# A change to a kernel

A Trainium2 kernel in Tile. Each change is traced through the code before it is run; then its result is given, and at the end why.

## The inputs

From the reference program:

~~~python
D_MODEL = 1024
BATCH = 1
SEQ = 256
DEPTH = 2
CHUNK = 64
Q_BLOCK = 128
HEAD_DIM = 64
FOX_HEADS = 8
FOX_DIM = FOX_HEADS * HEAD_DIM
GLA_HEADS = 4
GLA_DK = 64
GLA_DV = 128
GLA_QK = GLA_HEADS * GLA_DK
GLA_V = GLA_HEADS * GLA_DV
GLA_RANK = 16
GLA_TAU = 16.0
MIX_WIDTH = FOX_DIM + GLA_V
IN_COLS = 3 * FOX_DIM + FOX_HEADS + 2 * GLA_QK + 2 * GLA_V + GLA_RANK
S5_GROUP = 16
S5_GROUPS = D_MODEL // S5_GROUP
S5_STATE = 64
D_FF = 2816
N_EXPERTS = 8
TOP_K = 2
EXPERT_FF = 2816
N_EVEN = (DEPTH + 1) // 2
N_ODD = DEPTH // 2
EPS = 1e-6
DEPTH_2 = 1
CTX_LEN = 256
GRID_W = 64
N_MOD = 6
DA_HEADS = 8
DA_QK = 64
DA_V = 2 * DA_QK
DA_QK_COLS = DA_HEADS * 2 * DA_QK
DA_WIDTH = DA_HEADS * DA_V
ROPE_THETA = 10000.0
ROPE_FREQS = DA_QK // 4
RW_HEADS = 16
RW_HEAD = 64
RW_WIDTH = RW_HEADS * RW_HEAD
RW_W_LORA = 64
RW_A_LORA = 64
RW_G_LORA = 128
RW_SHIFT_CH = 3 * RW_WIDTH + RW_W_LORA + RW_A_LORA + RW_G_LORA
RW_LN_EPS = 64e-5
L2_EPS = 1e-12
N_BRANCH = 2
PEER_HEADS = 8
def setup_inputs(seed=0):
    out = dict(first_inputs(seed))
    for name, value in second_inputs(seed + 1).items():
        if name != "x":
            out[name + "_2"] = value
    return out
def setup_inputs(seed=0):
    import zlib
    import numpy as np
    out = dict(_drawn_inputs(seed))
    spreads = {}
    factors = {'e_gla_b2': 7.483,
     'e_gla_norm': 3.203,
     'o_norm_mix': 4.398,
     'o_mod_mix_b': 3.004,
     'o_lam_re': 64.0,
     'o_b_re': 2.898,
     'o_c_im': 2.9,
     'b_mod_2': 2.897,
     'norm1_g_2': 4.469,
     'q_norm_g_2': 8.0,
     'k_norm_g_2': 8.0,
     'diff_out_g_2': 39.144,
     'rw_w_up_2': 22.558,
     'rw_a_up_2': 4.417,
     'rw_ln_g_2': 55.464,
     'rw_ln_b_2': 64.0,
     'norm2_g_2': 23.744,
     'diff_lambda_2': 2.7,
     'rw_k_a_2': 2.767}
    for name, (base, spread) in spreads.items():
        noise = np.random.default_rng([zlib.crc32(name.encode()), seed]).standard_normal(out[name].shape)
        drawn = base * np.exp(spread * noise) if base else spread * noise
        out[name] = jnp.asarray(drawn.astype(out[name].dtype))
    for name, factor in factors.items():
        out[name] = (out[name] * factor).astype(out[name].dtype)
    return out
~~~

## The kernel

This version passes the check below. Parts that the changes do not touch are left out, as marked.

~~~python
import math
from contextlib import ExitStack
import numpy as np
import concourse.bass as bass
import concourse.tile as tile
from concourse import mybir
F32, F32R = mybir.dt.float32, mybir.dt.float32r
U32 = mybir.dt.uint32
I32 = mybir.dt.int32
AF = mybir.ActivationFunctionType
OP = mybir.AluOpType
AX = mybir.AxisListType
PSUM, DRAM = bass.MemoryType.PSUM, bass.MemoryType.DRAM
T = 256
# ... lines 15 to 33 left out
assert all((n > 64) == (s0 < NPAIR) for _, s0, n in PARTS)
TURN = [(r, g) for a, b in ((0, 5), (0, 6)) for i in range(3) for r, g in ((b, 2 * i), (b, 2 * i + 1), (a, i + 3 * (b - 5)))]
CX = 4
EARLY = -1
# ... lines 38 to 43 stand in the diff
    return np.ascontiguousarray(v.reshape(-1, 128).T)
def xlay(x):
    return np.ascontiguousarray(x.T.reshape(-1, 128, x.shape[0]).transpose(1, 0, 2))
def wlay(w, g=256):
    k, n = w.shape
    return np.ascontiguousarray(w.reshape(k // 128, 128, n // g, g).transpose(2, 1, 0, 3))
def host(inp):
    g = {k: np.asarray(v) for k, v in inp.items()}
    A = {}
    pv = {}
    A["x"] = xlay(g["x"][0])
    eye = np.eye(128, dtype=np.float32)
    A["ident"] = eye
    s = np.arange(128)
    A["cmask"] = np.where(s[None, :] <= s[:, None], 0.0, NEG).astype(np.float32)
    oh = np.zeros((128, 8 * 128), np.float32)
# ... lines 60 to 63 left out
    for i, L in enumerate((64, 32, 16, 8, 4, 2, 1)):
# ... lines 65 to 73 left out
    pv["c2"] = cols(g["c_2"])
    pv["cctx"] = cols(g["c_ctx_2"])
    for n in ("e_norm_mix", "e_norm_ffn", "o_norm_mix", "o_norm_ffn", "final_norm", "norm1_g_2", "norm2_g_2"):
        pv[n] = cols(g[n])
    w = g["e_w_in"][0]
    fq, fk, fv, ff, gq, gk, gv, gg, glr = np.split(w, np.cumsum([512, 512, 512, 8, 256, 256, 512, 512]), axis=1)
    small = np.zeros((1024, 64), np.float32)
# ... lines 81 to 84 left out
    fb = np.zeros((128, 1), np.float32)
# ... lines 86 to 105 left out
        return np.repeat(v.reshape(8, 8, 64), 16, axis=1).transpose(1, 0, 2)
# ... lines 107 to 110 left out
    pv["par16"] = np.stack([(s // 16) % 2 == 0, (s // 16) % 2 == 1], axis=1).astype(np.float32)
    pv["par64"] = np.stack([s < 64, s >= 64], axis=1).astype(np.float32)
    pv["grp16"] = (s[:, None] // 16 == np.arange(8)[None, :]).astype(np.float32)
    pv["router"] = g["o_router"][0].reshape(8, 128, 8).transpose(1, 0, 2).reshape(128, 64)
    pv["iota8"] = np.tile(np.arange(8, dtype=np.float32), (128, 1))
    A["m_gu"] = np.stack([np.concatenate([wlay(g["o_exp_gate"][0][e], 128), wlay(g["o_exp_up"][0][e], 128)], axis=3) for e in range(8)])
    A["m_dn"] = g["o_exp_down"][0].reshape(8, 11, 2, 128, 1024).transpose(0, 1, 3, 2, 4)
    pv["caps"] = np.tile(np.array([32 * u for u in UNITS], np.float32), (128, 1))
    pv["offs"] = np.tile(np.array([OFFS[r] for r in range(8)], np.float32), (128, 1))
    pv["tiebrk"] = np.tile(7.0 - np.arange(8, dtype=np.float32), (128, 1))
    pv["rowslot"] = np.stack([s0 + s % n for _, s0, n in PARTS], axis=1).astype(np.float32)
    A["iotas"] = np.tile(np.arange(NSLOT, dtype=np.float32), (128, 1))
    A["before"] = (s[:, None] < s[None, :]).astype(np.float32)
# ... lines 124 to 127 left out
    dl = np.zeros((128, 4), np.float32)
# ... lines 129 to 131 left out
    bd = (s[:, None] // 64 == s[None, :] // 64).astype(np.float32)
# ... lines 133 to 135 left out
    pm = np.zeros((128, 128), np.float32)
# ... lines 137 to 143 left out
    inv = (np.float32(10000.0) ** (-np.arange(16, dtype=np.float32) / np.float32(16))).astype(np.float32)
    row = (tt // 64).astype(np.float32)
    col = (tt % 64).astype(np.float32)
    axis = ch // 32
    ang = np.where(axis[:, None] == 0, row[None, :], col[None, :]).astype(np.float32) * inv[ch % 16][:, None]
    A["rope"] = np.stack([np.cos(ang), np.sin(ang)], axis=1).astype(np.float32)
# ... lines 150 to 152 left out
    lo = np.concatenate([g["rw_w_up_2"][0], g["rw_a_up_2"][0]], axis=1).transpose(1, 0, 2).reshape(128, 2, 8, 128)
    A["lora"] = np.concatenate([lo, g["rw_g_up_2"][0].reshape(128, 1, 8, 128)], axis=1).transpose(2, 0, 1, 3)
    for n in ("rw_k_k", "rw_k_a", "rw_ln_g", "rw_ln_b"):
        pv[n] = cols(g[n + "_2"])
    pv["r_k"] = cols(g["rw_r_k_2"])
    c64 = np.arange(64)
    st = (c64[:, None] < c64[None, :]).astype(np.float32)
    inc = (c64[:, None] <= c64[None, :]).astype(np.float32)
# ... lines 161 to 167 stand in the diff
    A["w_bb"] = wlay(g["w_branch_b_2"][0])
    A["w_out"] = wlay(g["w_out_2"][0])
    A["wq"] = wlay(g["peer_wq_2"][0])
    A["keys"] = g["peer_keys_2"][0].transpose(3, 0, 1, 2)
    A["iota128"] = np.tile(np.arange(128, dtype=np.float32), (128, 1))
# ... lines 173 to 175 left out
    for n, v in pv.items():
        off[n] = (o, v.shape[1])
        o += v.shape[1]
        parts.append(v)
    A["pv"] = np.concatenate(parts, axis=1)
    return {k: np.ascontiguousarray(v) for k, v in A.items()}, off
class Pair:
    def __init__(self, hi, lo):
        self.hi, self.lo = hi, lo
    def __getitem__(self, i):
        return Pair(self.hi[i], self.lo[i])
class Slots:
    def __init__(self, parts, cols=slice(None)):
        self.parts, self.cols = parts, cols
        self.each = parts[0].hi.shape[1]
    def __getitem__(self, i):
        if isinstance(i[1], slice):
# ... lines 193 to 195 left out
class Ring:
    def __init__(self, pairs):
        self.pairs, self.i = pairs, 0
    def next(self, shape):
        self.i += 1
        p = self.pairs[self.i % len(self.pairs)]
        return Pair(*(t.rearrange("p (a b) -> p a b", b=shape[-1]) for t in (p.hi, p.lo)))
class K:
    def __init__(self, ctx, tc, A, off, out, stop=None):
        self.ctx, self.tc, self.nc, self.A, self.off, self.out, self.stop = ctx, tc, tc.nc, A, off, out, stop
        self.P = ctx.enter_context(tc.tile_pool(name="persist", bufs=1))
        self.bank = "b"
# ... lines 208 to 210 left out
    def psum(self, name="b", bank=None):
        self.n += 1
        return self.ps[bank or self.bank].tile([128, 512], F32, tag="b", name=f"{name}{self.n}")
    def banks(self, c, **n):
        self.ps = {b: c.enter_context(self.tc.tile_pool(name=f"psum_{b}{self.n}", bufs=k, space=PSUM)) for b, k in n.items()}
        self.bank = next(iter(n))
        self.nt = c.enter_context(self.tc.tile_pool(name=f"norm{self.n}", bufs=1, side="right"))
    def wslot(self, src, shape=(128, 8, 256)):
        self.n += 1
        t = self.W.tile([128, 2048], F32, tag="w", name=f"w{self.n}")
        size = int(np.prod(shape[1:]))
        v = t[:, :size]
        if len(shape) == 3:
            v = v.rearrange("p (a b) -> p a b", a=shape[1])
        self.nc.sync.dma_start(v, src)
        return v
    def const(self, name, shape, dt=F32):
        t = self.P.tile(list(shape), dt, name="c_" + name)
        self.nc.sync.dma_start(t, self.A[name])
        return t
    def pvec(self, name, i=None):
        o, n = self.off[name]
        return self.pv[:, o:o + n] if i is None else self.pv[:, o + i:o + i + 1]
    def setup(self):
        nc, P = self.nc, self.P
        self.pv = self.const("pv", [128, sum(n for _, n in self.off.values())])
        self.x = self.P.tile([128, KT, T], F32, name="xT")
        nc.sync.dma_start(self.x, self.A["x"])
        self.ident = self.const("ident", [128, 128])
        self.ones_d = P.tile([128, 128], F32, name="ones_d")
        nc.vector.memset(self.ones_d, 1.0 / D)
        self.ones = P.tile([128, T], F32, name="ones")
# ... lines 243 to 248 left out
    def conds(self, p):
# ... lines 250 to 255 left out
        self.c2 = p.tile([128, KT, 32], F32, name="c2")
# ... lines 257 to 283 left out
        b, self.bank = self.bank, "m"
        self.mods(g0, g1)
        self.bank = b
    def modscale(self, norm, scale, name):
        t = self.P.tile([128, KT], F32, tag="modscale", name=name, bufs=2)
        self.nc.vector.scalar_tensor_tensor(t, scale, 1.0, self.pvec(norm), op0=OP.add, op1=OP.mult)
        return t
    def rstd(self, ps, n=T, scale=1.0, eps=None, name="rs"):
# ... lines 292 to 301 left out
        ps = self.psum("ms")
# ... lines 303 to 307 left out
    def norm(self, x, scale, shift, out, r=None):
# ... lines 309 to 339 left out
    def pair(self, p, shape, name, tags=(None, None), **kw):
# ... lines 341 to 354 left out
    def wT(self, ps, w, h, kt=KT):
# ... lines 356 to 358 left out
        ps = [self.psum(name, b) for b in (self.bank if len(self.bank) == 2 else 2 * self.bank)]
# ... lines 360 to 371 left out
    def wpair(self, src, eng=None):
        _, a, b = src.shape
# ... lines 374 to 397 left out
    def layer0_mix(self, outer):
        nc, tc, A = self.nc, self.tc, self.A
        mod = self.mod
        r = self.stats(self.x)
        with tc.tile_pool(name="modsfirst", bufs=MF) as self.Wm0:
# ... lines 403 to 405 left out
        with ExitStack() as c:
# ... lines 407 to 431 left out
            la = p.tile([128, 2, T], F32, name="la")
# ... lines 433 to 529 left out
    def gla(self, p, tp, gq, gk, gv, gg, b, lmask, mix):
# ... lines 531 to 534 left out
        def diag(lv, lhs, rhs):
            for o in range(2):
                ps = self.psum("gl")
                r = slice(64 * o, 64 * o + 64)
                for half in range(2):
                    sl = slice(128 * half, 128 * half + 128)
                    for m in range(2):
                        c0 = 128 * (2 * half + m)
# ... lines 543 to 545 left out
        for lv, L in enumerate((128, 64, 32, 16, 8, 4, 2, 1)):
            f = tp.tile([128, 2, T], F32, tag="f", name=f"f{L}")
            nb = T // (2 * L)
# ... lines 549 to 590 left out
        nc, tc, A, mod = self.nc, self.tc, self.A, self.mod
# ... lines 592 to 619 left out
        ps = self.psum("gu")
        for j in range(2):
            self.wT(ps[:, 256 * j:256 * j + 256], ws[:, :, 128 * j:128 * j + 128], h)
        t = tp.tile([128, T], F32, tag="sg", name=f"sg{self.n}")
        nc.scalar.activation(t, ps[:, :256], AF.Silu)
        nc.vector.tensor_mul(out, ps[:, 256:512], t)
    def s5_a(self, p, lr, li, dt, n, name):
# ... lines 627 to 630 left out
        mag, co, si, fr, fi, t0, t1, t2 = (tl(i) for i in ("mag", "cos", "sin", "fr", "fi", "t0", "t1", "t2"))
# ... lines 632 to 635 left out
        v.tensor_scalar(t1, t1, 12582912.0, None, op0=OP.subtract)
# ... lines 637 to 641 left out
        nc.scalar.activation(co, t1, AF.Sin, bias=self.halfpi)
# ... lines 643 to 665 left out
    def s5_tables(self, p):
        nc, tc, A = self.nc, self.tc, self.A
# ... lines 668 to 676 left out
        with tc.tile_pool(name="s5pre", bufs=1) as q:
            dte = q.tile([128, 8], F32, name="dte")
            nc.scalar.activation(dte, self.pvec("s5_dtc"), AF.Exp)
            for hf in range(2):
# ... lines 681 to 687 left out
                mag, co, si, fr, fi, t0, t1 = self.s5_a(q, lam[:, 0], lam[:, 1], dtc.rearrange("p t s -> p (t s)"), 256, "ch")
# ... lines 689 to 699 left out
        with tc.tile_pool(name="s5pre2", bufs=1) as q:
# ... lines 701 to 706 left out
            mag, co, si, fr, fi, t0, t1 = self.s5_a(q, self.pvec("s5_lr"), self.pvec("s5_li"), dte, 32, "st")
# ... lines 708 to 743 left out
            pw = q.tile([128, 7, 2, 32], F32, name="pw")
# ... lines 745 to 756 left out
    def layer1_mix(self):
        nc, tc, A, mod = self.nc, self.tc, self.A, self.mod
        v = nc.vector
        sc = self.modscale("o_norm_mix", mod[:, 56:64], "sc2")
        with ExitStack() as c:
# ... lines 762 to 823 left out
            for s in range(4):
                ws = self.wpair(A["s5_glu"][s])
                for m in range(2):
                    ps = self.psum("glu")
                    self.wT(ps[:, :T], ws[:, :, 128 * m:128 * m + 128], yh)
                    sg = tp.tile([128, T], F32, tag="sgm", name=f"sgm{s}{m}")
# ... lines 830 to 834 left out
    def route_begin(self):
        nc, v, mod = self.nc, self.nc.vector, self.mod
        sc = self.moe_sc = self.modscale("o_norm_ffn", mod[:, 80:88], "sc3")
        rt = self.pvec("router").rearrange("p (k e) -> p k e", k=8)
        rw = self.P.tile([128, KT, 8], F32, name="rw")
        v.tensor_mul(rw, rt, sc.rearrange("p (k o) -> p k o", o=1).to_broadcast([128, KT, 8]))
        ps = self.psum("rc")
# ... lines 842 to 845 left out
        ps = self.psum("lg")
# ... lines 847 to 871 left out
        ps, xt, rc = self.routed
# ... lines 873 to 887 left out
        both = q.tile([128, 2, 8], F32, name="both")
# ... lines 889 to 905 left out
        v.tensor_tensor(w8, row(key), col(key), op=OP.is_gt)
        v.tensor_reduce(rank, w8, axis=AX.X, op=OP.add)
        v.tensor_tensor(w8, row(rank), col(io), op=OP.is_equal)
# ... lines 909 to 913 left out
        v.tensor_tensor(w9, row(io), col(rank), op=OP.is_equal)
# ... lines 915 to 944 left out
        nc, tc, A, mod = self.nc, self.tc, self.A, self.mod
# ... lines 946 to 960 left out
                    self.before = q.tile([128, 128], F32, name="before")
# ... lines 962 to 1004 left out
    turn = 0
    def experts(self, wp, tp, hp, xs, xp, tb, order, acc):
        nc, A = self.nc, self.A
# ... lines 1008 to 1070 left out
        for r, g0 in TURN:
# ... lines 1072 to 1087 left out
            for (_, s0, n), ya in zip(parts, live[r]):
                nt = min(128 // n, nf)
                for f0 in range(0, nf, nt):
# ... lines 1091 to 1105 left out
                    sg = tp.tile([128, 128], F32, tag="sg", name=f"msg{self.n}")
# ... lines 1107 to 1120 left out
        for _ in tail:
            pass
    def moe_general(self, sc, gates, acc):
        nc, tc, A = self.nc, self.tc, self.A
        v = nc.vector
        v.memset(acc, 0.0)
        with tc.tile_pool(name="mgenh", bufs=1) as p:
# ... lines 1128 to 1130 left out
        nc, tc, A = self.nc, self.tc, self.A
# ... lines 1132 to 1159 left out
        def tile(name, dt=F32):
            return self.nt.tile([128, T], dt, tag="sq", name=name, bufs=4)
# ... lines 1162 to 1165 left out
        ps = self.psum("ms")
# ... lines 1167 to 1188 left out
    def layer2_mix(self):
        nc, tc, A, mod = self.nc, self.tc, self.A, self.mod
        m2 = mod[:, 96:144]
        with ExitStack() as c:
# ... lines 1193 to 1201 left out
            with ExitStack() as c2:
# ... lines 1203 to 1256 left out
                def gates(i):
                    for t in GATES.get(i, ()):
                        ps = self.psum("gz", "k")
                        self.wT(ps[:, :T], self.w2(50 + t), h2[:, :, T:])
                        sg = self.rt.tile([128, T], F32, tag="sg", name=f"gz{t}", bufs=1)
# ... lines 1262 to 1275 left out
        nc, tc, A = self.nc, self.tc, self.A
        v_ = nc.vector
# ... lines 1278 to 1289 left out
        ps = self.psum("lam")
# ... lines 1291 to 1296 left out
        v_ = nc.vector
        tp = self.dt
        u = self.n
        ps = self.psum("qk")
# ... lines 1301 to 1313 left out
    def diff_head(self, hd, h2, oa):
        nc, A = self.nc, self.A
        v_ = nc.vector
        tp = self.dt
# ... lines 1318 to 1323 left out
        ps = self.psum("v")
        self.wT(ps, self.w2(16 + hd), h2)
        vc = tp.tile([128, 512], F32, tag="e0", name=f"dvc{hd}")
        nc.scalar.copy(vc, ps)
        ps = self.psum("v")
        for i in range(4):
            nc.tensor.transpose(ps[:, 128 * i:128 * i + 128], vc[:, 128 * i:128 * i + 128], self.ident)
        vt = tp.tile([128, 4, 128], F32, tag="v", name=f"dv{hd}")
        nc.scalar.copy(vt, ps.rearrange("p (i c) -> p i c", i=4))
        pTs = []
        for qt in range(2):
            st = tp.tile([128, 8], F32, tag="st", name=f"dst{hd}{qt}", bufs=2)
            es = []
            for m in range(2):
                r = slice(64 * m, 64 * m + 64)
# ... lines 1339 to 1342 left out
                nc.scalar.activation(e, ps, AF.Exp, bias=st[:, m:m + 1], accum_out=st[:, 2 + m:3 + m])
# ... lines 1344 to 1349 left out
            for kt in range(4):
                nc.tensor.transpose(pt[:, 128 * kt:128 * kt + 128], es[0][:, 128 * kt:128 * kt + 128], self.ident)
            pT = tp.tile([128, 512], F32, tag="pT", name=f"dpT{hd}{qt}", bufs=2)
            nc.scalar.copy(pT, pt)
            pTs.append(pT)
        po = self.psum("o")
        for qt, pT in enumerate(pTs):
# ... lines 1357 to 1361 left out
        nc.tensor.matmul(pn[:, :T], self.ones[:, :128], sq[:, :T], start=True, stop=True)
        r = self.rstd(pn[:, :T], scale=1.0 / 128)
# ... lines 1364 to 1366 left out
    def shift(self, ps, j, out):
# ... lines 1368 to 1370 left out
        nc.scalar.activation(out, ps, AF.Copy, scale=w[1])
        nc.vector.scalar_tensor_tensor(out[:, :, 1:], ps[:, :, :T - 1], w[0], out[:, :, 1:], op0=OP.mult, op1=OP.add)
        nc.vector.scalar_tensor_tensor(out[:, :, :T - 1], ps[:, :, 1:], w[2], out[:, :, :T - 1], op0=OP.mult, op1=OP.add)
    def rwkv_setup(self, c, h2):
        nc, tc, A = self.nc, self.tc, self.A
        v_ = nc.vector
        p = self.rp = c.enter_context(tc.tile_pool(name="rw", bufs=1))
        self.rt = c.enter_context(tc.tile_pool(name="rwt", bufs=2))
        def cst(name, shape):
            t = p.tile(shape, F32, name="r_" + name)
            nc.sync.dma_start(t, A[name])
            return t
# ... lines 1383 to 1389 stand in the diff
        v_.memset(self.lneps[:, 1:2], 1e-12)
        self.ka1 = p.tile([128, 8], F32, name="ka1")
        v_.tensor_scalar(self.ka1, self.pvec("rw_k_a"), -1.0, 1.0, op0=OP.mult, op1=OP.add)
        self.hb = p.tile([128, 32], F32, name="hb")
        o = self.off["w0"][0]
        v_.tensor_scalar(self.hb, self.pv[:, o:o + 32], 0.5, None, op0=OP.mult)
        self.pad = [p.tile([128, 16, 64], F32, name=f"pad{i}") for i in range(2)]
# ... lines 1397 to 1402 stand in the diff
        self.shift(ps.rearrange("p (s t) -> p s t", s=2), 24, self.lw)
        nc.scalar.activation(self.lw[0:64], self.lw[0:64], AF.Tanh)
        self.sgd = p.tile([128, 1, T], F32, name="sgd")
        ps = self.psum("gd")
        self.wT(ps[:, :T], self.w2(49), h2[:, :, T:])
        self.shift(ps[:, None, :T], 25, self.sgd)
        nc.scalar.activation(self.sgd, self.sgd, AF.Tanh, scale=0.5)
        v_.tensor_scalar(self.sgd, self.sgd, 0.5, 0.5, op0=OP.mult, op1=OP.add)
    def rw_scores(self, i, h2):
        nc, A = self.nc, self.A
        v_ = nc.vector
        g_ = nc.gpsimd
        p, tp = self.rp, self.rt
        lora = p.tile([128, 3, 128], F32, tag="lora", name=f"lora{i}", bufs=2)
        nc.sync.dma_start(lora, A["lora"][i])
        def proj(name, j, n):
            out = p.tile([128, n // T, T], F32, tag=name, name=f"{name}{i}", bufs=2 if name == "v" else 1)
            ps = self.psum(name, "k")
# ... lines 1421 to 1449 stand in the diff
        r = proj("r", i, T)
        kk = p.tile([128, 2, T], F32, tag="kk", name=f"kk{i}")
        sq = tp.tile([128, 2, T], F32, tag="sq", name=f"ksq{i}", bufs=1)
        v_.tensor_scalar(kk, k, self.pvec("rw_k_k", i), None, op0=OP.mult)
        nc.scalar.activation(sq, kk, AF.Square)
        ps = self.psum("kn")
# ... lines 1456 to 1509 stand in the diff
        ps = self.psum("bo")
        nc.tensor.matmul(ps[:, :T], self.bd, sq[:, 0], start=True, stop=True)
        bg = p.tile([128, 2, T], F32, tag="bg", name=f"bg{i}", bufs=2)
        v_.tensor_mul(bg[:, 0], v[:, 1], ps[:, :T])
        ps = self.psum("gu")
        nc.tensor.matmul(ps[:, :T], lora[:, 2], self.sgd[:, 0], start=True, stop=True)
        nc.scalar.copy(bg[:, 1], ps[:, :T])
        return v, AL, MA, MR, BKt, WC, bg
    def rw_chain(self, i, st, TT, ob):
        nc = self.nc
        v_ = nc.vector
        g_ = nc.gpsimd
        p, tp = self.rp, self.rt
        v, AL, MA, MR, BKt, WC, bg = st
        hb = slice(64 * (i % 2), 64 * (i % 2) + 64)
        y = p.tile([128, 2, T], F32, tag="y", name=f"y{i}")
        S = None
        for c in range(8):
            n = f"{i}_{c}"
            s, cc = divmod(c, 4)
            UV = tp.tile([128, 2, 128], F32, tag="UV", name="UV" + n)
            g_.memset(UV[0:64], 0.0)
            ps = self.psum("vt")
            for d in range(2):
                nc.tensor.transpose(ps[:64, 128 * d:128 * d + 128], v[:, s, 64 * (3 - cc if d else cc):64 * (3 - cc if d else cc) + 64], self.ident)
            nc.scalar.copy(UV[64:128], ps[:64, :256].rearrange("p (d x) -> p d x", d=2))
            R = tp.tile([128, 2, 2, 64], F32, tag="R", name="R" + n)
# ... lines 1537 to 1558 stand in the diff
                        nc.tensor.matmul(ps[rr, 64 * d:64 * d + 64], UV[:, d, rr], MR[:, d, o, cc], start=False, stop=d == o == 1, skip_group_check=True)
                nc.scalar.copy(y[:, :, 64 * cc:64 * cc + 64], ps[:, :128].rearrange("p (d t) -> p d t", d=2))
                if cc == 3:
# ... lines 1562 to 1571 stand in the diff
                v_.tensor_add(Sn, pv, S)
                v_.tensor_mul(Sn, Sn, wc)
            S = Sn
        yt = y
        v_.tensor_add(yt[:, 0], y[:, 0], y[:, 1, ::-1])
        ps = self.psum("mu")
# ... lines 1578 to 1580 left out
        ps = self.psum("var")
        nc.tensor.matmul(ps[:, :T], self.bd, yt[:, 1], start=True, stop=True)
        rs = self.rstd(ps[:, :T], eps=self.lneps[:, 0:1], scale=1.0 / 64)
        v_.tensor_mul(yt[:, 0], yt[:, 0], rs)
        v_.tensor_scalar(yt[:, 0], yt[:, 0], self.pvec("rw_ln_g", i), self.pvec("rw_ln_b", i), op0=OP.mult, op1=OP.add)
        g_.tensor_add(yt[:, 0], yt[:, 0], bg[:, 0])
# ... lines 1587 to 1589 left out
        else:
            nc.sync.dma_start(ob[:, i], yt[:, 1])
    def rw_inverse(self, i, M):
# ... lines 1593 to 1599 stand in the diff
        ps = self.psum("ga")
        for t in range(16):
            for b in range(4):
                nc.tensor.matmul(ps[32 * b:32 * b + 32, 16 * t:16 * t + 16], A[:, :, 16 * b + t], self.ident[:64, 16 * b:16 * b + 16], start=True, stop=True)
# ... lines 1604 to 1607 left out
        for t in range(1, 16):
            v_.tensor_mul(pr[:, :t, :t], G[:, t:t + 1, :t].to_broadcast([128, t, t]), X[:, :t, :t].rearrange("p u s -> p s u"))
            v_.tensor_reduce(X[:, t, :t], pr[:, :t, :t], axis=AX.X, op=OP.add, negate=True)
        for b in range(4):
            rr = slice(32 * b, 32 * b + 32)
            v_.tensor_copy(self.pad[0][rr, :, 16 * b:16 * b + 16], X[rr])
            nc.gpsimd.tensor_copy(self.pad[1][rr, :, 16 * b:16 * b + 16], X[rr].rearrange("p t s -> p s t"))
        hb = 64 * (i % 2)
        half = [slice(hb, hb + 32), slice(hb + 32, hb + 64)]
        hb = slice(hb, hb + 64)
        if i < 2:
            self.TT = self.TT if i else p.tile([128, 32, 64], F32, name="TT")
        TT = self.TT
        Tv = TT[hb].rearrange("p i (b t) -> p t b i", b=4)
        for g in range(4):
            ps = self.psum("tb")
            for t in range(4):
                nc.tensor.transpose(ps[:64, 128 * t:128 * t + 128], self.pad[0][:, 4 * g + t], self.ident)
            e = nc.scalar.copy if g % 2 else v_.tensor_copy
            e(Tv[:, 4 * g:4 * g + 4], ps[:64].rearrange("p (t b i) -> p t b i", t=4, b=4))
        ps = self.psum("tc")
# ... lines 1629 to 1634 left out
        pv = ps[:64].rearrange("p (t i) -> p i t", t=16)
        nc.scalar.activation(T0, pv, AF.Copy, scale=ev[:64])
        v_.tensor_scalar(T2[:, :, 16:32], pv[:32], od[:32], None, op0=OP.mult)
        ps = self.psum("p1")
        for a in range(32):
            for h in range(2):
                rr = slice(32 * h, 32 * h + 32)
                nc.tensor.matmul(ps[rr, 16 * a:16 * a + 16], A[rr, a, rr], T0[rr, a], start=True, stop=True)
        nc.scalar.activation(P1[hb], ps[:64].rearrange("p (i t) -> p i t", i=32), AF.Copy, scale=od[:64])
        p2 = self.psum("p2")
        for a in range(32):
            nc.tensor.matmul(p2[:32, 16 * a:16 * a + 16], TT[half[0], a, 0:32], P1[half[0], a], start=True, stop=True)
        v_.tensor_sub(T2[:, :, 0:16], T0[0:32], p2[:32].rearrange("p (i t) -> p i t", i=32))
        ps = self.psum("p3")
        for a in range(32):
            for h in range(2):
                nc.tensor.matmul(ps[32 * h:32 * h + 16, 16 * a:16 * a + 16], P1[half[h], a], TT[half[h], a, 32 * h + 16:32 * h + 32], start=True, stop=True)
        for h in range(2):
            nc.scalar.activation(TT[half[h], :, 32 * h + 16:32 * h + 32][0:16], ps[32 * h:32 * h + 16].rearrange("p (i t) -> p i t", i=32), AF.Copy, scale=-1.0)
        for g in range(2):
            sl = slice(16 * g, 16 * g + 16)
            ps = self.psum("p4")
            for a in range(16):
                nc.tensor.matmul(ps[32:64, 32 * a:32 * a + 32], A[0:32, 16 * g + a, 32:64], T2[:, 16 * g + a], start=True, stop=True)
            (nc.scalar.copy if g else v_.tensor_copy)(P2[half[1], sl], ps[32:64].rearrange("p (i t) -> p i t", i=16))
            ps = self.psum("p5")
# ... lines 1661 to 1667 stand in the diff
        tp = c.enter_context(tc.tile_pool(name="mgt", bufs=MB))
        ma = c.enter_context(tc.tile_pool(name="mgd", bufs=1, space=DRAM)).tile([128, KT, T], F32, name="ma")
        def load(src, k, name):
            t = tp.tile([128, T], F32, tag="t", name=f"{name}{k}")
            nc.sync.dma_start(t, src[:, k])
            return t
        def sigmoid(i):
            t = load(sz, i, "sg")
# ... lines 1676 to 1683 stand in the diff
        sums = self.rp.tile([128, 2, T], F32, tag="kk", name="sums")
        self.r2 = self.late.tile([128, T], F32, name="r2")
        chain()
# ... lines 1687 to 1690 left out
        for b, wo in enumerate((A["w_ba"], A["w_bb"])):
            for s in range(4):
                self.bank = "d" if b == 0 else ("a", "d", "ki")[s % 3]
                ws = self.wpair(wo[s], nc.gpsimd if b == 0 else None)
                for i, ps in enumerate(self.wT2("br", ws, h2[:, :, T * b:T * b + T]), 2 * s):
                    sg = sigmoid(KT * b + i)
                    v.tensor_mul(sg, ps[:, :T], sg)
                    if b == 0:
                        nc.sync.dma_start(ma[:, i], sg)
                    else:
                        v.tensor_add(sg, sg, load(ma, i, "ma"))
                        self.split(sg, h2[:, i, :T])
        for s in range(4):
            self.bank = ("d", "ki", "a")[s % 3]
            for i, ps in enumerate(self.wT2("res", self.wpair(A["w_out"][s]), h2[:, :, :T]), 2 * s):
# ... lines 1706 to 1711 left out
        ps = self.psum("ms", "k")
        for j in range(2):
            nc.tensor.matmul(ps[:, :T], self.ones_d, sums[:, j], start=j == 0, stop=j == 1)
        nc.scalar.activation(self.r2, ps[:, :T], AF.Sqrt, bias=self.eps)
        v.reciprocal(self.r2, self.r2)
    def peer(self):
        nc, tc, A, mod = self.nc, self.tc, self.A, self.mod
        v_ = nc.vector
# ... lines 1720 to 1722 left out
        with ExitStack() as c:
# ... lines 1724 to 1737 left out
            with ExitStack() as c2:
                self.W = c2.enter_context(tc.tile_pool(name="weights4", bufs=4))
                self.Wh = c2.enter_context(tc.tile_pool(name="weights4h", bufs=8))
                for hd in self.peer_route(c2, h, idx, iota, xd):
# ... lines 1742 to 1749 left out
            with ExitStack() as c2:
# ... lines 1751 to 1799 left out
            xr = act[:, 0:KT]
# ... lines 1801 to 1804 left out
    def peer_route(self, c, h, idx, iota, xd):
        nc, tc, A = self.nc, self.tc, self.A
        v_ = nc.vector
        p = c.enter_context(tc.tile_pool(name="pr", bufs=1))
        tp = c.enter_context(tc.tile_pool(name="prt", bufs=2))
        keys = p.tile([128, 8, 2, 128], F32, name="keys")
        iota16 = iota[:, :16]
        R = p.tile([128, 2, 3, 128], F32, name="routed")
# ... lines 1813 to 1854 left out
        self.bank = "r"
# ... lines 1856 to 1867 left out
        v_ = self.nc.vector
# ... lines 1869 to 1876 left out
    def run(self):
# ... lines 1878 to 1906 left out
        with tc.tile_pool(name="late", bufs=1) as self.late:
# ... lines 1908 to 1911 left out
def body(tc, A, off, out, stop=None):
# ... lines 1913 to 1919 left out
    A = {n: nc.dram_tensor(n, a.shape, mybir.dt.from_np(a.dtype), kind="ExternalInput").ap() for n, a in arrays.items()}
# ... lines 1921 to 1926 left out
~~~

## The check

Each version is built for the chip and then run in the instruction-level simulator with its race detector on. The run must end, and the outputs must be finite and agree with the reference within bounds. A version can fail by a data race, a semaphore race, a deadlock, NaN or inf, wrong values, a read of memory that it has not written, or a refusal by the build. The simulator fills memory that was never written with NaN and refuses most reads of bytes that still belong to an earlier tile. Tile gives a tile its slot at its first write; tiles of one tag take their slots in the order in which the code first writes them, while other ready work may be reordered; a deadlock over slots is found when the kernel is built. The race detector takes semaphore waits and drains, with what follows from them, as order. Queue order serves between TensorE's matmuls and transposes, except in the row-tile case below; on another engine it does not order a compute instruction's write after an earlier compute instruction's read, whatever the distance. It also counts as data races, when nothing orders them, two engines on one PSUM bank and 32-partition quadrant, reads included; two matmuls from different row tiles of one tiling mode into one bank and quadrant; and two Pool instructions in which different Q7 cores both read or both write the same 16 partitions, the cores being counted from each operand's start partition. A wait on an engine's compute instruction covers its earlier compute instructions. Most reads of SBUF or PSUM bytes last written under another tensor's name are refused, padding included.

## Change 1, to the kernel above

~~~diff
--- before.py
+++ after.py
@@ -38,6 +38,7 @@
 GATES = {0: (0, 1), 1: (2, 3), 2: (4, 5), 3: (6, 7), 4: (8, 9), 5: (10, 11), 6: (12, 13, 14, 15)}
 WB, MB = 5, 6
 MF = 8
+ELB, BKB = 1, 2
 TURN += [(r, g) for r in (1, 2, 3, 4, 7) for g in range(6)]
 def cols(v):
     v = np.asarray(v, np.float32).reshape(-1)
@@ -161,7 +162,7 @@
     wm = np.concatenate([st, inc], axis=1)
     A["wmask"] = np.stack([np.concatenate([wm, wm]), np.concatenate([wm, wm[::-1]])], axis=1)
     A["eye32"] = np.tile(np.eye(32, dtype=np.float32), (4, 1))
-    sm = np.ones((128, 2 * T), np.float32)
+    sm = np.ones((128, T), np.float32)
     sm[:, 0::64] = 0.0
     A["smask"] = sm
     A["w_ba"] = wlay(g["w_branch_a_2"][0])
@@ -1383,7 +1384,7 @@
         self.wmask = cst("wmask", [128, 2, 128])
         self.eye32 = cst("eye32", [128, 32])
         xr = self.x.rearrange("p k t -> p (k t)")
-        self.smask = xr[:, 1536:]
+        self.smask = xr[:, 1536:1536 + T]
         nc.sync.dma_start(self.smask, A["smask"])
         self.lneps = p.tile([128, 2], F32, name="lneps")
         v_.memset(self.lneps[:, 0:1], 64e-5)
@@ -1397,6 +1398,7 @@
         self.apart = xr[:, :1536].rearrange("p (c o t) -> p c o t", c=12, o=2)
         for t in self.pad + [self.apart]:
             nc.gpsimd.memset(t, 0.0)
+        self.room = {}
         self.lw = p.tile([128, 2, T], F32, name="lw")
         ps = self.psum("lw")
         self.wT(ps, self.w2(48), h2)
@@ -1421,29 +1423,33 @@
             self.wT(ps[:, :n], self.w2(24 + j), h2 if n > T else h2[:, :, T:])
             self.shift(ps[:, :n].rearrange("p (s t) -> p s t", t=T), j, out)
             return out
-        lw = self.lw.rearrange("p s t -> p (s t)")
+        lw = self.lw
         c0 = math.exp(-0.5)
-        def decays(d):
-            pw, pa = self.psum("lo"), self.psum("la")
-            nc.tensor.matmul(pw, lora[0:64, d], lw[0:64], start=True, stop=True)
-            nc.tensor.matmul(pa, lora[64:128, d], lw[64:128], start=True, stop=True)
-            t = tp.tile([128, 7, T], F32, tag="el", name=f"el{i}_{d}", bufs=1)
-            sg, a, Pi = (t[:, 2 * m:2 * m + 2].rearrange("p s t -> p (s t)") for m in range(3))
-            E3 = t[:, 6]
-            nc.scalar.activation(sg, pw, AF.Tanh, bias=self.hb[:, 8 * d + i:8 * d + i + 1], scale=0.5)
-            nc.scalar.activation(a, pa, AF.Tanh, bias=self.hb[:, 16 + 8 * d + i:17 + 8 * d + i], scale=0.5)
-            v_.tensor_scalar(t[:, 0:4], t[:, 0:4], 0.5, 0.5, op0=OP.mult, op1=OP.add)
-            if d == 0:
-                v_.tensor_tensor_scan(Pi, self.smask, sg, 0.0, op0=OP.mult, op1=OP.add)
-            else:
-                v_.tensor_tensor_scan(Pi[:, ::-1], self.smask, sg[:, ::-1], 0.0, op0=OP.mult, op1=OP.add)
+        if i < 2:
+            room = {n: p.tile([128] + list(w), F32, tag=f"{n}{i}", name=f"{n}{i}") for n, w in
+                    dict(AL=(3, 2, 4, 64), MA=(2, 2, 2, 4, 64), MR=(2, 2, 4, 64), BKt=(14, 128), WC=(2, 2, 2, 4)).items()}
+            g_.memset(room["WC"], 0.0)
+            self.room[i] = room
+        AL, MA, MR, BKt, WC = (self.room[i % 2][n] for n in ("AL", "MA", "MR", "BKt", "WC"))
+        def decays(s, d):
+            ps = self.psum("lo")
+            nc.tensor.matmul(ps[:, :T], lora[0:64, d], lw[0:64, s], start=True, stop=True)
+            nc.tensor.matmul(ps[:, T:], lora[64:128, d], lw[64:128, s], start=True, stop=True)
+            t = tp.tile([128, 4, T], F32, tag="el", name=f"el{i}_{s}{d}", bufs=ELB)
+            sg, a, Pi, E3 = (t[:, m] for m in range(4))
+            nc.scalar.activation(sg, ps[:, :T], AF.Tanh, bias=self.hb[:, 8 * d + i:8 * d + i + 1], scale=0.5)
+            nc.scalar.activation(a, ps[:, T:], AF.Tanh, bias=self.hb[:, 16 + 8 * d + i:17 + 8 * d + i], scale=0.5)
+            v_.tensor_scalar(t[:, 0:2], t[:, 0:2], 0.5, 0.5, op0=OP.mult, op1=OP.add)
+            turn = slice(None, None, -1) if d else slice(None)
+            v_.tensor_tensor_scan(Pi[:, turn], self.smask, sg[:, turn], 0.0, op0=OP.mult, op1=OP.add)
             v_.tensor_sub(sg, Pi, sg)
             nc.scalar.activation(sg, sg, AF.Exp, scale=-c0)
-            nc.scalar.activation(E3, Pi[:, T:], AF.Exp, scale=-c0)
-            ends = Pi.rearrange("p (s c t) -> p s c t", s=2, t=64)
+            if s:
+                nc.scalar.activation(E3, Pi, AF.Exp, scale=-c0)
+            ends = Pi.rearrange("p (c t) -> p c t", t=64)
             for o in range(2):
                 rr = slice(64 * o, 64 * o + 64)
-                nc.scalar.activation(WC[rr, d, o].rearrange("p (s c) -> p s c", s=2), (ends[:, :, ::-1, 0] if d else ends[:, :, :, 63])[rr], AF.Exp, scale=-c0)
+                nc.scalar.activation(WC[rr, s, d, o], (ends[:, ::-1, 0] if d else ends[:, :, 63])[rr], AF.Exp, scale=-c0)
             nc.scalar.activation(Pi, Pi, AF.Exp, scale=c0)
             return sg, a, Pi, E3
         k = proj("k", 8 + i, 512)
@@ -1456,54 +1462,46 @@
         nc.tensor.matmul(ps, self.bd, sq.rearrange("p j t -> p (j t)"), start=True, stop=True)
         rs = self.rstd(ps, 512, eps=self.lneps[:, 1:2])
         v_.tensor_mul(kk, kk, rs.rearrange("p (j t) -> p j t", j=2))
-        AL = p.tile([128, 2, 12, 64], F32, tag="AL", name=f"AL{i}", bufs=2)
-        MA = p.tile([128, 2, 2, 8, 64], F32, tag="MA", name=f"MA{i}", bufs=2)
-        MR = p.tile([128, 2, 2, 4, 64], F32, tag="MR", name=f"MR{i}", bufs=2)
-        BKt = p.tile([128, 2, 7, 128], F32, tag="BKt", name=f"BKt{i}", bufs=2)
-        WC = p.tile([128, 2, 2, 8], F32, tag="WC", name=f"WC{i}", bufs=2)
-        g_.memset(WC, 0.0)
-        for d in range(2):
-            n = f"{i}_{d}"
-            E1, a, E2, E3 = decays(d)
-            t1 = E1
-            def fl(x, s=None):
-                x = x.rearrange("p (s t) -> p s t", t=T) if len(x.shape) == 2 else x
-                if d:
-                    x = x[:, :, ::-1]
-                if s is None:
-                    return x.rearrange("p s (c t) -> p s c t", t=64)
-                return x[:, s].rearrange("p (c t) -> p c t", t=64)
-            BK = tp.tile([128, 8, 2, 64], F32, tag="BK", name="BK" + n, bufs=1)
-            BK5 = BK.rearrange("p (s c) a t -> p s c a t", s=2)
-            ap = self.apart
+        for s, d in ((0, 0), (0, 1), (1, 0), (1, 1)):
+            n = f"{i}_{s}{d}"
+            E1, a, E2, E3 = decays(s, d)
+            def fl(x):
+                return (x[:, ::-1] if d else x).rearrange("p (c t) -> p c t", t=64)
+            BK = tp.tile([128, 4, 2, 64], F32, tag="BK", name="BK" + n, bufs=BKB)
+            ap = self.apart[:, 4:12] if s else self.apart[:, 8 * d:8 * d + 4]
             for o in range(2):
                 rr = slice(64 * o, 64 * o + 64)
-                v_.tensor_mul(ap[rr, :8, o].rearrange("p (s c) t -> p s c t", s=2), fl(kk)[rr], fl(E1)[rr])
-                v_.tensor_mul(ap[rr, 8:, o], fl(r, 0)[rr], fl(E3[:, None], 0)[rr])
-                g_.tensor_copy(AL[rr, d], ap[rr, :, o])
-            g_.tensor_mul(t1, kk.rearrange("p s t -> p (s t)"), a)
-            v_.tensor_mul(BK5[:, :, :, 0], fl(t1), fl(E2))
+                v_.tensor_mul(ap[rr, 0:4, o], fl(kk[:, s])[rr], fl(E1)[rr])
+                if s:
+                    v_.tensor_mul(ap[rr, 4:8, o], fl(r[:, 0])[rr], fl(E3)[rr])
+                    g_.tensor_copy(AL[rr, 1:3, d], ap[rr, :, o].rearrange("p (m c) t -> p m c t", m=2))
+                else:
+                    g_.tensor_copy(AL[rr, 0, d], ap[rr, :, o])
+            g_.tensor_mul(E1, kk[:, s], a)
+            v_.tensor_mul(BK[:, :, 0], fl(E1), fl(E2))
             v_.tensor_scalar(a, a, self.pvec("rw_k_a", i), self.ka1[:, i:i + 1], op0=OP.mult, op1=OP.add)
-            g_.tensor_mul(a, a, k.rearrange("p s t -> p (s t)"))
-            v_.tensor_mul(BK5[:, :, ::-1, 1] if d else BK5[:, :, :, 1], *(x.rearrange("p (s c t) -> p s c t", s=2, t=64) for x in (a, E2)))
-            ps = self.psum("mc")
-            for c in range(4):
-                nc.tensor.matmul(ps[:, 128 * c:128 * c + 128], BK[:, c].rearrange("p a t -> p (a t)"), self.apart[:, c].rearrange("p o t -> p (o t)"), start=True, stop=True)
-            v_.tensor_mul(MA[:, d, :, 0:4].rearrange("p o c t -> p c o t"), ps.rearrange("p (c o t) -> p c o t", c=4, o=2),
-                          self.wmask[:, d, None, None, 0:64].to_broadcast([128, 4, 2, 64]))
-            zz = self.apart.rearrange("p (m c) o t -> p m c (o t)", m=3)
-            for c2 in range(2):
+            g_.tensor_mul(a, a, k[:, s])
+            v_.tensor_mul(BK[:, ::-1, 1] if d else BK[:, :, 1], *(x.rearrange("p (c t) -> p c t", t=64) for x in (a, E2)))
+            if s == 0:
                 ps = self.psum("mc")
-                for c in range(2):
-                    nc.tensor.matmul(ps[:, 256 * c:256 * c + 256], BK[:, 4 + 2 * c2 + c].rearrange("p a t -> p (a t)"), zz[:, 1:3, 2 * c2 + c], start=True, stop=True)
-                pv = ps.rearrange("p (c m o t) -> p m c o t", c=2, m=2, o=2)
-                for m, dst in enumerate((MA[:, d, :, 4 + 2 * c2:6 + 2 * c2], MR[:, d, :, 2 * c2:2 * c2 + 2])):
-                    v_.tensor_mul(dst.rearrange("p o c t -> p c o t"), pv[:, m], self.wmask[:, d, None, None, 64 * m:64 * m + 64].to_broadcast([128, 2, 2, 64]))
-            for s in range(2):
-                ps = self.psum("bt")
-                for c in range(4 - s):
-                    nc.tensor.transpose(ps[:, 128 * c:128 * c + 128], BK[:, 4 * s + c].rearrange("p a s -> p (a s)"), self.ident)
-                nc.scalar.copy(BKt[:, d, 4 * s:4 * s + 4 - s], ps.rearrange("p (c t) -> p c t", c=4)[:, :4 - s])
+                for c in range(4):
+                    nc.tensor.matmul(ps[:, 128 * c:128 * c + 128], BK[:, c].rearrange("p a t -> p (a t)"), ap[:, c].rearrange("p o t -> p (o t)"), start=True, stop=True)
+                v_.tensor_mul(MA[:, 0, d].rearrange("p o c t -> p c o t"), ps.rearrange("p (c o t) -> p c o t", c=4, o=2),
+                              self.wmask[:, d, None, None, 0:64].to_broadcast([128, 4, 2, 64]))
+            else:
+                zz = ap.rearrange("p (m c) o t -> p m c (o t)", m=2)
+                for c2 in range(2):
+                    ps = self.psum("mc")
+                    for c in range(2):
+                        nc.tensor.matmul(ps[:, 256 * c:256 * c + 256], BK[:, 2 * c2 + c].rearrange("p a t -> p (a t)"), zz[:, :, 2 * c2 + c], start=True, stop=True)
+                    pv = ps.rearrange("p (c m o t) -> p m c o t", c=2, m=2, o=2)
+                    for m, dst in enumerate((MA[:, 1, d, :, 2 * c2:2 * c2 + 2], MR[:, d, :, 2 * c2:2 * c2 + 2])):
+                        v_.tensor_mul(dst.rearrange("p o c t -> p c o t"), pv[:, m], self.wmask[:, d, None, None, 64 * m:64 * m + 64].to_broadcast([128, 2, 2, 64]))
+            ps = self.psum("bt")
+            for c in range(4 - s):
+                nc.tensor.transpose(ps[:, 128 * c:128 * c + 128], BK[:, c].rearrange("p a s -> p (a s)"), self.ident)
+            b0 = 8 * s + (4 - s) * d
+            nc.scalar.copy(BKt[:, b0:b0 + 4 - s], ps.rearrange("p (c t) -> p c t", c=4)[:, :4 - s])
         v = proj("v", 16 + i, 512)
         sq = tp.tile([128, 2, T], F32, tag="sq", name=f"bsq{i}", bufs=1)
         v_.scalar_tensor_tensor(sq[:, 0], r[:, 0], self.pvec("r_k", i), k[:, 1], op0=OP.mult, op1=OP.mult)
@@ -1537,22 +1535,22 @@
             ps = self.psum("R")
             if c:
                 for d in range(2):
-                    nc.tensor.matmul(ps[:64, 128 * d:128 * d + 128], AL[:, d, c], S[:, d].rearrange("p o x -> p (o x)"), start=d == 0, stop=False, skip_group_check=True)
+                    nc.tensor.matmul(ps[:64, 128 * d:128 * d + 128], AL[:, s, d, cc], S[:, d].rearrange("p o x -> p (o x)"), start=d == 0, stop=False, skip_group_check=True)
             for d in range(2):
                 for o in range(2):
                     c0_ = 64 * (2 * d + o)
-                    nc.tensor.matmul(ps[:64, c0_:c0_ + 64], MA[:, d, o, c], UV[:, d, 64 * o:64 * o + 64], start=c == d == o == 0, stop=d == o == 1, skip_group_check=True)
+                    nc.tensor.matmul(ps[:64, c0_:c0_ + 64], MA[:, s, d, o, cc], UV[:, d, 64 * o:64 * o + 64], start=c == d == o == 0, stop=d == o == 1, skip_group_check=True)
             v_.tensor_copy(R[hb], ps[:64, :256].rearrange("p (d o x) -> p d o x", d=2, o=2))
             ps = self.psum("U")
             for d in range(2):
                 for o in range(2):
                     c0_ = 64 * (2 * d + o)
-                    nc.tensor.matmul(ps[:64, c0_:c0_ + 64], TT[hb, d, o, c], R[hb, d, o], start=True, stop=True)
+                    nc.tensor.matmul(ps[:64, c0_:c0_ + 64], TT[hb, s, d, o, cc], R[hb, d, o], start=True, stop=True)
             nc.scalar.activation(UV[0:64], ps[:64, :256].rearrange("p (d x) -> p d x", d=2), AF.Copy, scale=-1.0)
             if s:
                 ps = self.psum("Y")
                 for d in range(2):
-                    nc.tensor.matmul(ps[:, 64 * d:64 * d + 64], S[:, d].rearrange("p o x -> p (o x)"), AL[:, d, 8 + cc], start=d == 0, stop=False, skip_group_check=True)
+                    nc.tensor.matmul(ps[:, 64 * d:64 * d + 64], S[:, d].rearrange("p o x -> p (o x)"), AL[:, 2, d, cc], start=d == 0, stop=False, skip_group_check=True)
                 for d in range(2):
                     for o in range(2):
                         rr = slice(64 * o, 64 * o + 64)
@@ -1562,10 +1560,10 @@
                     break
             ps = self.psum("S")
             for d in range(2):
-                nc.tensor.matmul(ps[:, 128 * d:128 * d + 128], BKt[:, d, c], UV[:, d], start=True, stop=True)
+                nc.tensor.matmul(ps[:, 128 * d:128 * d + 128], BKt[:, 8 * s + (4 - s) * d + cc], UV[:, d], start=True, stop=True)
             pv = ps[:, :256].rearrange("p (d o x) -> p d o x", d=2, o=2)
             Sn = p.tile([128, 2, 2, 64], F32, tag="S", name="S" + n, bufs=2)
-            wc = WC[:, :, :, c:c + 1].to_broadcast([128, 2, 2, 64])
+            wc = WC[:, s, :, :, cc:cc + 1].to_broadcast([128, 2, 2, 64])
             if c == 0:
                 v_.tensor_mul(Sn, pv, wc)
             else:
@@ -1593,7 +1591,7 @@
         nc = self.nc
         v_ = nc.vector
         p = self.rp
-        A = M.rearrange("p d o c t -> p (d o c) t")[0:64]
+        A = M.rearrange("p s d o c t -> p (s d o c) t")[0:64]
         ev, od = self.pvec("par16", 0), self.pvec("par16", 1)
         Gp = p.tile([128, 2, 16, 16], F32, tag="T0", name=f"G{i}")
         G, pr = Gp[:, 0], Gp[:, 1]
@@ -1661,7 +1659,7 @@
             for a in range(16):
                 nc.tensor.matmul(ps[0:32, 32 * a:32 * a + 32], P2[half[1], 16 * g + a], TT[half[1], 16 * g + a, 32:64], start=True, stop=True)
             v_.tensor_scalar(TT[half[0], sl, 32:64], ps[:32].rearrange("p (i t) -> p i t", i=16), -1.0, None, op0=OP.mult)
-        return TT.rearrange("p (d o c) t -> p d o c t", d=2, o=2)
+        return TT.rearrange("p (s d o c) t -> p s d o c t", s=2, d=2, o=2)
     def merge(self, c, sz, oa, ob, h2, gate, chain):
         nc, tc, A = self.nc, self.tc, self.A
         v = nc.vector
@@ -1676,8 +1674,7 @@
             nc.gpsimd.tensor_scalar(t, t, 0.5, 0.5, op0=OP.mult, op1=OP.add)
             return t
         room = [self.pair(self.Wh, [128, 512], f"ring{j}", ("wh", "wl")) for j in range(4)]
-        for pool, tag, shape, nb in ((self.rp, "MA", [128, 2, 2, 8, 64], 2), (self.rp, "BKt", [128, 2, 7, 128], 2), (self.rp, "AL", [128, 2, 12, 64], 2), (self.rt, "el", [128, 7, T], 1)):
-            size = int(np.prod(shape[1:]))
+        for pool, tag, size, nb in ((self.rp, "MA0", 2048, 1), (self.rp, "BKt0", 1792, 1), (self.rp, "AL0", 1536, 1), (self.rp, "MR0", 1024, 1), (self.rt, "el", 4 * T, ELB)):
             t = pool.tile([128, size], F32R, tag=tag, name="ring" + tag, bufs=nb)
             room += [Pair(t[:, j:j + 512], t[:, j + 512:j + 1024]) for j in range(0, size - 1023, 1024)]
         self.Wh = Ring(room)
~~~

### Trace

1. The hunks, in the diff's order.
- `ELB, BKB = 1, 2`: buffer counts for tags `el` and `BK`.
- Host `smask` shrinks from 512 to 256 columns; `self.smask` becomes `xr[:, 1536:1792]`.
- `self.room = {}` is added in `rwkv_setup`.
- `rw_scores`: `AL, MA, MR, BKt, WC` become two persistent sets, tags `AL0`, `AL1` and so on, made for `i < 2`. `decays(s, d)` works on 256 columns, takes one PSUM tile `lo` in place of `lo` and `la`, and an `el` tile of [128, 4, 256].
- The main loop runs over `(s, d)`; `BK` is [128, 4, 2, 64] with two buffers; `ap` is a window of `self.apart`; `BKt` is indexed from `b0`.
- `rw_chain`: new indices for `AL`, `MA`, `TT`, `BKt`, `WC`.
- `rw_inverse`: the order of the 32 blocks becomes `(s d o c)` on entry and on return.
- `merge`: the ring borrows tags `MA0`, `BKt0`, `AL0`, `MR0`, `el`.

2. The PSUM tile in `decays`. Before the change, `pw, pa = self.psum("lo"), self.psum("la")` were two live tiles, each [128, 512] fp32, 2 KiB per partition, hence two banks. Now `ps = self.psum("lo")` is one bank, written by
`nc.tensor.matmul(ps[:, :T], lora[0:64, d], lw[0:64, s], start=True, stop=True)` and
`nc.tensor.matmul(ps[:, T:], lora[64:128, d], lw[64:128, s], start=True, stop=True)`.
First trip, `i = 0, s = 0, d = 0`: the first has K = 64 from partitions 0 to 63, M = 128, N = 256, and writes bytes 0 to 1023 of the bank on partitions 0 to 127. The second has K = 64 from partitions 64 to 127, the same M and N, and writes bytes 1024 to 2047 on the same partitions.

3. Are these different row tiles of one tiling mode? The Trainium skill, "TensorE: Matmul & The Clock Gate", states that the row of the tile position comes from the partition where the two operands start, and that matmuls in distinct row groups run concurrently. The first sits at row 0, the second at row 64, and both have shape 64 by 128. They are different row tiles of one mode, and both cover all four quadrants of the bank.

4. Does anything order them? They are adjacent TensorE instructions. The second reads `lora` and `lw`, neither of which the first writes, and its output columns are disjoint from the first's, so no data dependency links them. No instruction of another engine stands between the two lines; the readers `nc.scalar.activation(sg, ps[:, :T], ...)` and `nc.scalar.activation(a, ps[:, T:], ...)` come after both. Tile gives these two TensorE instructions on one PSUM tile queue order only, and the check does not accept queue order across row tiles of one tiling mode that write one bank and quadrant. The Trainium skill, "PSUM — Partial Sum Buffer", states that different row tiles must not access one bank together, that software has to synchronise them, and that such a pair raises the collision error. The separate tile `la` was the only thing keeping them apart, and the diff removes it. This is a data race of the PSUM bank kind, at the first call of `decays` and at each of the four calls per `i`.

5. Written-bits in that bank. The second `start=True` clears the bits over the bank but leaves the data, and both matmuls are complete groups, so `ps[:, :T]` would keep its values. The accumulation flags add no second fault.

6. Could the build stop earlier on slots? Tag `el` has one buffer: the tile of trip (0,1) needs the release of trip (0,0), whose last reader is `v_.tensor_mul(BK[:, ::-1, 1] if d else BK[:, :, 1], ...)` on `a` and `E2`. That needs a `BK` slot, and two exist; `BK` of a trip is released by that trip's `mc` matmuls and `bt` transposes, which do not wait on the next `el`. No cycle forms. In `merge`, `pool.tile([128, size], F32R, tag="MA0", bufs=1)` waits for the release of `room[0]`, last used at `i = 6` by `rw_inverse` and `rw_chain`. The call order of the chains against `merge` and the body of `wpair` are left out. Among printed lines, the chain for `i = 7` uses only set 1, which the ring does not borrow.

7. Space. Each set holds AL 3·2·4·64 = 1536, MA 2048, MR 1024, BKt 14·128 = 1792 and WC 32 elements, the same as the old tiles, and two sets equal two buffers. `el` falls from 1792 to 1024 elements; `BK` goes from one tile of 1024 to two of 512. The ring sizes 2048, 1792, 1536, 1024, 1024 match their tags and give 2 + 1 + 1 + 1 + 1 = 6 pairs, against 2 + 1 + 1 + 1 = 5 before. Usage shrinks by 3 KiB per partition.

8. Windows of `self.apart` (12 blocks). Trip (0,0) uses blocks 0 to 3, trip (0,1) blocks 8 to 11, trips (1,0) and (1,1) blocks 4 to 11. Each write is `ap[rr, ..., o]` with `rr` the half belonging to `o`, so the off-diagonal halves keep the zeros of `nc.gpsimd.memset(t, 0.0)`. Trip (1,0) overwrites blocks 8 to 11 after the matmuls and Pool copies of (0,1) read them; these are accesses to one tile, whose write-after-read order Tile tracks.

9. Writes before reads. `E3` is written under `if s:` and read under `if s:`. `AL[:, 0, d]` is filled at `s = 0`, `AL[:, 1:3, d]` at `s = 1`, both partition halves; the chain reads `AL[:, s, d, cc]` and `AL[:, 2, d, cc]`, all covered. `BKt`: `b0` is 0, 4, 8, 11 with 4, 4, 3, 3 blocks, filling 0 to 13. The chain index `8 * s + (4 - s) * d + cc` gives 0 at `c = 0, d = 0`, 7 at `c = 3, d = 1`, 13 at `c = 6, d = 1`; `c = 7` leaves by `break` first. `MA[:, 0, d]` is written whole, `MA[:, 1, d]` and `MR[:, d]` in two halves by `c2`.

10. `WC` is cleared once per set. The activations write only `WC[rr, s, d, o]`, the diagonal half, four chunk ends each, so the other half stays zero for later `i`. A set is rewritten at `i + 2`; correctness needs `rw_chain(i)` traced before `rw_scores(i + 2)`, and those calls are left out.

11. Scan and layout. `smask` has 256 columns with zeros at 0, 64, 128, 192, so each chunk restarts in either direction, matching `Pi[:, turn]` of 256. `A` is flattened as `(s d o c)` and `TT` is returned with the same split, read as `TT[hb, s, d, o, cc]`; the 32 blocks keep their correspondence. The Pool lines `g_.tensor_copy(AL[rr, ...], ap[rr, ...])` have both operands starting at the same partition.

12. Weighing. Indices, shapes, zero halves and space close in steps 7 to 11, and no slot cycle shows in printed lines. The fault of step 4 does not depend on the schedule: two adjacent matmuls from row tiles 0 and 64 write one bank on all quadrants with queue order alone between them. A slot deadlock in `merge` or a misordered reuse of a set would depend on lines left out and ranks below it. The run is expected to stop on a data race at `ps` in the first `decays(0, 0)`.

Verdict before the run: it fails with a data race (chance of passing: 6 in 100).

### Result

The version failed with a data race.

~~~text
PsumBankConflict: PSUM bank conflict (core 0): PE WRITE(lo1948_18251) and the earlier PE WRITE(lo1948_18251) both use PSUM bank 1, partitions 0-31, and nothing orders them: the earlier instruction is PE instruction #8790 and engine PE is only synchronized with PE instructions through #8764. PSUM collision: two Tensor Engine matmuls from different row tiles (stationary operands at SBUF partitions 0 and 64, tiling mode 64x128) write the same PSUM bank quadrant (partitions 0-127 and 0-127) without ordering. The PE array runs different row tiles of one tiling mode concurrently; on trn2 this is NRT error 1004 (PSUM_COLLISION) at 4 or more fp32 columns per matmul and silently wrong sums at 1-2 columns.
Prior Instruction I-18252 :  PE Matmult wait:S[DMAHW0_49]>=944 out=[dt.float32@lo1948_18251_set:[[512, 128], [1, 256]]] in=[dt.float32@lw_18047_set:[[512, 64], [1, 256]], dt.float32@lora0_18151_set:[[384, 64], [1, 128]]] start_tensor_calc=True stop_tensor_calc=True tile_size=(64, 128) tile_position=(0, 0) 
Current Instruction I-18253 :  PE Matmult out=[dt.float32@lo1948_18251_set+256:[[512, 128], [1, 256]]] in=[dt.float32@lw_18047_set+32768:[[512, 64], [1, 256]], dt.float32@lora0_18151_set+24576:[[384, 64], [1, 128]]] start_tensor_calc=True stop_tensor_calc=True tile_size=(64, 128) tile_position=(64, 0)  update:S[PE_49]+=2
~~~

## Trying a fix

Steps 2 to 4 found this fault. `lo1948` is the `ps` of `decays`; I-18252 at tile_position (0, 0) and I-18253 at (64, 0), offset 256, are its two matmuls in bank 1. A repair must give the second product its own bank again.

~~~diff
--- before.py
+++ after.py
@@ -1433,11 +1433,11 @@
         AL, MA, MR, BKt, WC = (self.room[i % 2][n] for n in ("AL", "MA", "MR", "BKt", "WC"))
         def decays(s, d):
-            ps = self.psum("lo")
-            nc.tensor.matmul(ps[:, :T], lora[0:64, d], lw[0:64, s], start=True, stop=True)
-            nc.tensor.matmul(ps[:, T:], lora[64:128, d], lw[64:128, s], start=True, stop=True)
+            pw, pa = self.psum("lo"), self.psum("la")
+            nc.tensor.matmul(pw[:, :T], lora[0:64, d], lw[0:64, s], start=True, stop=True)
+            nc.tensor.matmul(pa[:, :T], lora[64:128, d], lw[64:128, s], start=True, stop=True)
             t = tp.tile([128, 4, T], F32, tag="el", name=f"el{i}_{s}{d}", bufs=ELB)
             sg, a, Pi, E3 = (t[:, m] for m in range(4))
-            nc.scalar.activation(sg, ps[:, :T], AF.Tanh, bias=self.hb[:, 8 * d + i:8 * d + i + 1], scale=0.5)
-            nc.scalar.activation(a, ps[:, T:], AF.Tanh, bias=self.hb[:, 16 + 8 * d + i:17 + 8 * d + i], scale=0.5)
+            nc.scalar.activation(sg, pw[:, :T], AF.Tanh, bias=self.hb[:, 8 * d + i:8 * d + i + 1], scale=0.5)
+            nc.scalar.activation(a, pa[:, :T], AF.Tanh, bias=self.hb[:, 16 + 8 * d + i:17 + 8 * d + i], scale=0.5)
             v_.tensor_scalar(t[:, 0:2], t[:, 0:2], 0.5, 0.5, op0=OP.mult, op1=OP.add)
             turn = slice(None, None, -1) if d else slice(None)
~~~

Two live tiles cannot share a bank, so row tiles 0 and 64 no longer meet. Each tile is written and read on columns 0 to 255 only. Two live PSUM tiles per `decays` is the count the passing kernel had; four calls per `i` replace two, so slots rotate differently. SBUF use is unchanged. What remains is a fault hidden in the persistent sets or the ring of `merge`, whose callers are left out; steps 7 to 11 find none in the printed lines. Chance of passing: 84 in 100.

The patched version passed the check.

The run confirms that two banks remove the conflict, and that the persistent sets, the `(s, d)` loop and the `merge` ring agree with the reference in the simulator; the patched version was not run on a chip. The patch cures the fault. It gives up one part of the change, the single PSUM tile per `decays`. An enforced wait between the two matmuls would also serve, so the sentence above that a repair must give the second product its own bank is too strict.

## Why change 1 failed

The rule is that two matmuls from different row tiles of one tiling mode may not write one PSUM bank and quadrant without order between them. The Trainium skill, "PSUM — Partial Sum Buffer", and the check agree on it, and disjoint columns do not help. Before the change, the two live tiles `pw` and `pa` protected these lines.

A chip would be harmed too: that page reports error 1004 from 4 fp32 columns per matmul upward, and these write 256 (not run on a chip).

The trace in hindsight. Step 4 decided it, on the row positions from step 3; both hold. In step 6 the last reader of the `el` tile, `v_.tensor_mul(BK[:, ::-1, 1] if d else BK[:, :, 1], ...)`, reads `a` and `E2`, as `for x in (a, E2)` shows. Both are views of the same `el` tile, so the slot argument stands.

Steps 6 and 10 rested on left-out lines: the call order around `merge`, and `rw_chain(i)` against `rw_scores(i + 2)`. The failing version built, so it has no slot deadlock. The patched version changes only the PSUM tiles in `decays` and agrees with the reference in the simulator, which settles the reuse of the two sets there. The trace named no second fault, and the patched run showed none.

To carry over. When a change merges two PSUM tiles into column halves of one tile, check the start partitions of the operands of the matmuls that write it. If they are different row tiles of one tiling mode that write a common 32-partition quadrant of the bank with only queue order between them, give each its own bank or put an enforced wait between them.
